# Evacuating and splitting the first four input-projection columns of the MLA mixer around a three-slot staging tag

A Trainium2 kernel in Tile, reviewed for correctness before it was run.

## The reference

~~~python
import jax, jax.numpy as jnp
from jax import lax
import numpy as np
D_MODEL = 2048
BATCH = 1
SEQ = 256
DEPTH = 2
CHUNK = 64
N_META = 16
N_MIXERS = 2
N_MLA = (DEPTH + N_MIXERS - 1) // N_MIXERS
N_LRU = DEPTH // N_MIXERS
MLA_HEADS = 16
Q_LORA = 512
KV_LORA = 512
QK_NOPE = 128
QK_ROPE = 64
V_HEAD = 128
ROPE_THETA = 10000.0
Q_BLOCK = 128
D_RNN = D_MODEL
RNN_BLOCKS = 16
RNN_BW = D_RNN // RNN_BLOCKS
CONV_W = 4
LRU_C = 8.0
D_FF = -(-8 * D_MODEL // (3 * 256)) * 256
RMS_EPS = 1e-6
NEG_BIG = -1e30
kernel_name = 'hybrid_mla_rglru_streaming_trunk'
def rms_norm(x, g):
    xf = x.astype(jnp.float32)
    y = xf * lax.rsqrt(jnp.mean(xf * xf, axis=-1, keepdims=True) + RMS_EPS)
    return (y * g.astype(jnp.float32)).astype(x.dtype)
def chunk_ids(n):
    pos = jnp.arange(n)
    return jnp.where(pos < N_META, 0, 1 + (pos - N_META) // CHUNK)
def apply_rope(x, cos, sin):
    xf = x.astype(jnp.float32)
    x1, x2 = jnp.split(xf, 2, axis=-1)
    out = jnp.concatenate([x1 * cos - x2 * sin, x2 * cos + x1 * sin], axis=-1)
    return out.astype(x.dtype)
def mla_mixer(h, w_in, q_norm, kv_norm, w_uq, w_ukv, w_o):
    B, T, _ = h.shape
    proj = h @ w_in
    c_q, c_kv, k_rope = jnp.split(proj, [Q_LORA, Q_LORA + KV_LORA], axis=-1)
    c_q = rms_norm(c_q, q_norm)
    c_kv = rms_norm(c_kv, kv_norm)
    q = (c_q @ w_uq).reshape(B, T, MLA_HEADS, QK_NOPE + QK_ROPE)
    q_nope, q_rope = jnp.split(q, [QK_NOPE], axis=-1)
    kv = (c_kv @ w_ukv).reshape(B, T, MLA_HEADS, QK_NOPE + V_HEAD)
    k_nope, v = jnp.split(kv, [QK_NOPE], axis=-1)
    pos = jnp.arange(T, dtype=jnp.float32)
    inv_freq = ROPE_THETA ** (-jnp.arange(0, QK_ROPE, 2, dtype=jnp.float32) / QK_ROPE)
    ang = pos[:, None] * inv_freq[None, :]
    cos, sin = jnp.cos(ang), jnp.sin(ang)
    q_rope = apply_rope(q_rope, cos[:, None, :], sin[:, None, :])
    k_rope = apply_rope(k_rope, cos, sin)
    scale = (QK_NOPE + QK_ROPE) ** -0.5
    n_blk = -(-T // Q_BLOCK)
    t_pad = n_blk * Q_BLOCK
    pad = ((0, 0), (0, t_pad - T), (0, 0), (0, 0))
    q_nope = jnp.pad(q_nope, pad)
    q_rope = jnp.pad(q_rope, pad)
    k_chunk = chunk_ids(T)
    q_chunk = chunk_ids(t_pad)
    def attend_block(i):
        s = i * Q_BLOCK
        qn = lax.dynamic_slice_in_dim(q_nope, s, Q_BLOCK, axis=1)
        qr = lax.dynamic_slice_in_dim(q_rope, s, Q_BLOCK, axis=1)
        qc = lax.dynamic_slice_in_dim(q_chunk, s, Q_BLOCK)
        scores = (jnp.einsum('bqhd,bkhd->bhqk', qn, k_nope)
                  + jnp.einsum('bqhd,bkd->bhqk', qr, k_rope)).astype(jnp.float32) * scale
        mask = k_chunk[None, :] <= qc[:, None]
        scores = jnp.where(mask[None, None], scores, NEG_BIG)
        p = jax.nn.softmax(scores, axis=-1).astype(v.dtype)
        return jnp.einsum('bhqk,bkhd->bqhd', p, v)
    out = lax.map(attend_block, jnp.arange(n_blk))
    out = jnp.moveaxis(out, 0, 1).reshape(B, t_pad, MLA_HEADS * V_HEAD)[:, :T]
    return out @ w_o
def rglru_mixer(h, w_in, conv_w, conv_b, w_ga, b_ga, w_gx, b_gx, lam, w_o):
    B, T, _ = h.shape
    xb, yb = jnp.split(h @ w_in, 2, axis=-1)
    yb = jax.nn.gelu(yb, approximate=True)
    xb = lax.conv_general_dilated(
        xb, conv_w[:, None, :], window_strides=(1,), padding=[(CONV_W - 1, 0)],
        dimension_numbers=('NWC', 'WIO', 'NWC'), feature_group_count=D_RNN) + conv_b
    xg = xb.reshape(B, T, RNN_BLOCKS, RNN_BW)
    r = jax.nn.sigmoid(jnp.einsum('btnc,ncd->btnd', xg, w_ga) + b_ga).reshape(B, T, D_RNN)
    i = jax.nn.sigmoid(jnp.einsum('btnc,ncd->btnd', xg, w_gx) + b_gx).reshape(B, T, D_RNN)
    log_a = -LRU_C * r.astype(jnp.float32) * jax.nn.softplus(-lam.astype(jnp.float32))
    a = jnp.exp(log_a)
    b = jnp.sqrt(-jnp.expm1(2.0 * log_a)) * (i * xb).astype(jnp.float32)
    def combine(lhs, rhs):
        a1, b1 = lhs
        a2, b2 = rhs
        return a1 * a2, a2 * b1 + b2
    _, hs = lax.associative_scan(combine, (a, b), axis=1)
    return (hs.astype(h.dtype) * yb) @ w_o
def swiglu(h, w_gu, w_down):
    g, u = jnp.split(h @ w_gu, 2, axis=-1)
    return (jax.nn.silu(g) * u) @ w_down
def setup_inputs(seed: int = 0) -> dict:
    key = jax.random.key(seed)
    ks = jax.random.split(key, 24)
    f32 = jnp.float32
    def dense(k, shape, fan_in):
        return jax.random.normal(k, shape, f32) * (fan_in ** -0.5)
    def gain(k, shape):
        return 1.0 + 0.02 * jax.random.normal(k, shape, f32)
    x = jax.random.normal(ks[0], (BATCH, SEQ, D_MODEL), f32)
    meta_tokens = jax.random.normal(ks[1], (N_META, D_MODEL), f32)
    norm_mix = gain(ks[2], (DEPTH, D_MODEL))
    norm_ffn = gain(ks[3], (DEPTH, D_MODEL))
    norm_final = gain(ks[4], (D_MODEL,))
    mla_w_in = dense(ks[5], (N_MLA, D_MODEL, Q_LORA + KV_LORA + QK_ROPE), D_MODEL)
    mla_q_norm = gain(ks[6], (N_MLA, Q_LORA))
    mla_kv_norm = gain(ks[7], (N_MLA, KV_LORA))
    mla_w_uq = dense(ks[8], (N_MLA, Q_LORA, MLA_HEADS * (QK_NOPE + QK_ROPE)), Q_LORA)
    mla_w_ukv = dense(ks[9], (N_MLA, KV_LORA, MLA_HEADS * (QK_NOPE + V_HEAD)), KV_LORA)
    mla_w_o = dense(ks[10], (N_MLA, MLA_HEADS * V_HEAD, D_MODEL), MLA_HEADS * V_HEAD)
    lru_w_in = dense(ks[11], (N_LRU, D_MODEL, 2 * D_RNN), D_MODEL)
    lru_conv_w = dense(ks[12], (N_LRU, CONV_W, D_RNN), CONV_W)
    lru_conv_b = 0.01 * jax.random.normal(ks[13], (N_LRU, D_RNN), f32)
    lru_w_gate_a = dense(ks[14], (N_LRU, RNN_BLOCKS, RNN_BW, RNN_BW), RNN_BW)
    lru_b_gate_a = 0.01 * jax.random.normal(ks[15], (N_LRU, RNN_BLOCKS, RNN_BW), f32)
    lru_w_gate_x = dense(ks[16], (N_LRU, RNN_BLOCKS, RNN_BW, RNN_BW), RNN_BW)
    lru_b_gate_x = 0.01 * jax.random.normal(ks[17], (N_LRU, RNN_BLOCKS, RNN_BW), f32)
    a_c = jax.random.uniform(ks[18], (N_LRU, D_RNN), f32, 0.9, 0.999)
    a0 = a_c ** (1.0 / LRU_C)
    lru_lambda = jnp.log(a0) - jnp.log1p(-a0)
    lru_w_o = dense(ks[19], (N_LRU, D_RNN, D_MODEL), D_RNN)
    ffn_w_gu = dense(ks[20], (DEPTH, D_MODEL, 2 * D_FF), D_MODEL)
    ffn_w_down = dense(ks[21], (DEPTH, D_FF, D_MODEL), D_FF)
    return {
        'x': x, 'meta_tokens': meta_tokens,
        'norm_mix': norm_mix, 'norm_ffn': norm_ffn, 'norm_final': norm_final,
        'mla_w_in': mla_w_in, 'mla_q_norm': mla_q_norm, 'mla_kv_norm': mla_kv_norm,
        'mla_w_uq': mla_w_uq, 'mla_w_ukv': mla_w_ukv, 'mla_w_o': mla_w_o,
        'lru_w_in': lru_w_in, 'lru_conv_w': lru_conv_w, 'lru_conv_b': lru_conv_b,
        'lru_w_gate_a': lru_w_gate_a, 'lru_b_gate_a': lru_b_gate_a,
        'lru_w_gate_x': lru_w_gate_x, 'lru_b_gate_x': lru_b_gate_x,
        'lru_lambda': lru_lambda, 'lru_w_o': lru_w_o,
        'ffn_w_gu': ffn_w_gu, 'ffn_w_down': ffn_w_down,
    }
def reference(x, meta_tokens, norm_mix, norm_ffn, norm_final,
              mla_w_in, mla_q_norm, mla_kv_norm, mla_w_uq, mla_w_ukv, mla_w_o,
              lru_w_in, lru_conv_w, lru_conv_b, lru_w_gate_a, lru_b_gate_a,
              lru_w_gate_x, lru_b_gate_x, lru_lambda, lru_w_o,
              ffn_w_gu, ffn_w_down):
    B = x.shape[0]
    meta = jnp.broadcast_to(meta_tokens.astype(x.dtype)[None], (B, N_META, D_MODEL))
    h = jnp.concatenate([meta, x], axis=1)
    for layer in range(DEPTH):
        j = layer // N_MIXERS
        hn = rms_norm(h, norm_mix[layer])
        if layer % N_MIXERS == 0:
            mix = mla_mixer(hn, mla_w_in[j], mla_q_norm[j], mla_kv_norm[j],
                            mla_w_uq[j], mla_w_ukv[j], mla_w_o[j])
        else:
            mix = rglru_mixer(hn, lru_w_in[j], lru_conv_w[j], lru_conv_b[j],
                              lru_w_gate_a[j], lru_b_gate_a[j],
                              lru_w_gate_x[j], lru_b_gate_x[j],
                              lru_lambda[j], lru_w_o[j])
        h = h + mix
        h = h + swiglu(rms_norm(h, norm_ffn[layer]), ffn_w_gu[layer], ffn_w_down[layer])
    h = rms_norm(h, norm_final)
    return h[:, N_META:]
_drawn_inputs = setup_inputs
def setup_inputs(seed=0):
    import zlib
    import numpy as np
    out = dict(_drawn_inputs(seed))
    spreads = {}
    factors = {'norm_mix': 4.532,
     'norm_ffn': 2.718,
     'norm_final': 8.177,
     'mla_q_norm': 8.0,
     'mla_kv_norm': 8.0,
     'lru_b_gate_a': 53.694,
     'lru_b_gate_x': 41.494,
     'lru_conv_b': 6.718}
    for name, (base, spread) in spreads.items():
        noise = np.random.default_rng([zlib.crc32(name.encode()), seed]).standard_normal(out[name].shape)
        drawn = base * np.exp(spread * noise) if base else spread * noise
        out[name] = __import__('jax').numpy.asarray(drawn.astype(out[name].dtype))
    for name, factor in factors.items():
        out[name] = (out[name] * factor).astype(out[name].dtype)
    return out
~~~

## The kernel before

This version deadlocked:

~~~text
DeadlockException: Deadlock detected!
Tile cc3_552 (needed by I-553, InstTensorTensor from kernel.py::303) is waiting for a slot of tag 'v' of pool 'apool' (bufs=3); all of that tag's slots are held by cc0_546, cc1_548, cc2_550.
Tile raw15_562 (needed by I-563, InstDMACopy from kernel.py::113) is waiting for a slot of tag 'raw' of pool 'wpool' (bufs=6); all of that tag's slots are held by raw10_407, raw11_409, raw12_417, raw13_441, raw14_518, raw9_405.
If the tiles on a line above must be live at the same time, raise bufs= for their tag or give some of them another tag.
  line 793, in kernel: with tile.TileContext(nc) as tc:
~~~

~~~python
from contextlib import ExitStack
import numpy as np
import concourse.bass as bass
import concourse.tile as tile
from concourse import mybir
from concourse._compat import with_exitstack
F32 = mybir.dt.float32
F32R = mybir.dt.float32r
AF = mybir.ActivationFunctionType
ALU = mybir.AluOpType
P = 128
D = 2048
KD = D // P
SEQ = 256
META = 16
T = SEQ + META
CHUNK = 64
HEADS = 16
LORA = 512
KL = LORA // P
NOPE = 128
ROPE = 64
VH = 128
DFF = 5632
NF = DFF // P
CONV_W = 4
EPS = 1e-6
NEG = -1e30
SCALE = (NOPE + ROPE) ** -0.5
LRU_C = 8.0
FGROUPS = [(0, 16), (16, 32), (32, 44)]
LRU_GROUP = 4
QA, QB, QC = 0, META, META + 2 * CHUNK
VEC = {}
_n = 0
for _name, _w in [("gm0", KD), ("gf0", KD), ("gm1", KD), ("gf1", KD), ("gfin", KD),
                  ("qn", KL), ("kvn", KL), ("cw", CONV_W * KD), ("cb", KD),
                  ("ba", KD), ("bx", KD), ("lam", KD)]:
    VEC[_name] = _n
    _n += _w
NVEC = _n
CST = {}
_n = 0
for _name, _w in [("id", P), ("km", 2)]:
    CST[_name] = (_n, _n + _w)
    _n += _w
NCST = _n
RAW_BUFS = 6
W_BUFS = 6
@with_exitstack
def trunk(ctx: ExitStack, tc: tile.TileContext, a: dict):
    nc = tc.nc
    ctx.enter_context(tc.manual_schedule())
    cpool = ctx.enter_context(tc.tile_pool(name="cpool", bufs=1))
    xpool = ctx.enter_context(tc.tile_pool(name="xpool", bufs=1))
    wpool = ctx.enter_context(tc.tile_pool(name="wpool", bufs=3))
    tmp = ctx.enter_context(tc.tile_pool(name="tmp", bufs=2))
    ps_acc = ctx.enter_context(tc.tile_pool(name="ps_acc", bufs=4, space=bass.MemoryType.PSUM))
    vec = cpool.tile([P, NVEC], F32, name="vec")
    cst = cpool.tile([P, NCST], F32, name="cst")
    ones = cpool.tile([P, P], F32, name="ones")
    nc.gpsimd.memset(ones, 1.0)
    def v(name, i=0, n=1):
        c = VEC[name] + i
        return vec[:, c:c + n]
    def c(name):
        lo, hi = CST[name]
        return cst[:, lo:hi]
    ident = c("id")
    specs = []
    def add(ap, idx, cuts=None):
        base = len(specs)
        for i in idx:
            n = ap.shape[2]
            cc = cuts or (0, n // 2, n)
            for lo, hi in zip(cc, cc[1:]):
                specs.append((ap[i][:, lo:hi], hi - lo))
        return base
    b_win = add(a["w_in"], range(2 * KL + 1))
    b_att = len(specs)
    for j in range(HEADS // 2):
        add(a["w_att"], [j], [P * KL * x for x in (0, 2, 4, 5, 7)])
    b_wo = add(a["w_o"], range(KD))
    def add_ffn(l):
        gb, db = [], []
        for g, (f0, f1) in enumerate(FGROUPS):
            gb.append(add(a["w_gu"], range((l * NF + f0) * 2, (l * NF + f1) * 2)))
            db.append(add(a[f"w_dn{g}"], range(l * KD, (l + 1) * KD)))
        return gb, db
    ffn0 = add_ffn(0)
    b_xb, b_yb = {}, {}
    for n0 in range(0, KD, LRU_GROUP):
        for e, d in enumerate((b_xb, b_yb)):
            for n in range(n0, n0 + LRU_GROUP):
                d[n] = add(a["w_lin"], [2 * n + e])
    b_lo = add(a["w_lo"], range(KD))
    ffn1 = add_ffn(1)
    RAW, W, GATE = {}, {}, {}
    def tt(name, tag=None, bufs=None, n=T, dt=F32, pool=None):
        return (pool or tmp).tile([P, n], dt, tag=tag or name, name=name, bufs=bufs)
    def split(src, xh, xl):
        nc.scalar.copy(xh, src)
        nc.vector.tensor_tensor(xl, src, xh.bitcast(F32), op=ALU.subtract)
    def split_x(src, g, x, lo=0):
        xh, xl = x[0], x[1]
        nc.scalar.activation(xh[:, lo:], src[:, lo:], AF.Copy, scale=g)
        nc.vector.scalar_tensor_tensor(xl[:, lo:], src[:, lo:], g, xh[:, lo:].bitcast(F32),
                                       op0=ALU.mult, op1=ALU.subtract)
    def load(i):
        if i < len(specs):
            ap, n = specs[i]
            RAW[i] = wpool.tile([P, n], F32, tag="raw", name=f"raw{i}", bufs=RAW_BUFS)
            nc.sync.dma_start(out=RAW[i], in_=ap)
    def split_hi(i):
        if i < len(specs):
            W[i] = [wpool.tile([P, specs[i][1]], F32R, tag="wh", name=f"wh{i}", bufs=W_BUFS), None]
            nc.scalar.copy(W[i][0], RAW[i])
    def split_lo(i):
        if i < len(specs):
            wl = W[i][1] = wpool.tile([P, specs[i][1]], F32R, tag="wl", name=f"wl{i}", bufs=W_BUFS)
            nc.vector.tensor_tensor(wl, RAW.pop(i), W[i][0].bitcast(F32), op=ALU.subtract)
    def done(i):
        W.pop(i)
        split_hi(i + W_BUFS)
        split_lo(i + W_BUFS - 1)
        load(i + W_BUFS - 1 + RAW_BUFS)
    def mm3(ps, w, off, xs, ks, first, last, t0=0, both=False):
        wh, wl = w
        for j, k in enumerate(ks):
            x = xs[k]
            lo = (off + j) * P
            if both:
                nc.tensor.matmul(ps, lhsT=wh[:, lo:lo + P], rhs=x.both[:, :, t0:T], start=(k == first), stop=False)
                nc.tensor.matmul(ps[:, :T - t0], lhsT=wl[:, lo:lo + P], rhs=x[0][:, t0:T], start=False,
                                 stop=(k == last))
                continue
            xh, xl = x[0][:, t0:T], x[1][:, t0:T]
            nc.tensor.matmul(ps, lhsT=wh[:, lo:lo + P], rhs=xh, start=(k == first), stop=False)
            nc.tensor.matmul(ps, lhsT=wh[:, lo:lo + P], rhs=xl, start=False, stop=False)
            nc.tensor.matmul(ps, lhsT=wl[:, lo:lo + P], rhs=xh, start=False, stop=(k == last))
    def product(ps, i, xs, nk, t0=0, both=False, between=None):
        out = ps if both else ps[:, :T - t0]
        mm3(out, W[i], 0, xs, range(nk // 2), 0, nk - 1, t0, both)
        done(i)
        if between is not None:
            between()
        mm3(out, W[i + 1], 0, xs, range(nk // 2, nk), 0, nk - 1, t0, both)
    def acc_tile(name):
        return ps_acc.tile([P, 512], F32, tag="acc", name=name)
    class SumSq:
        def __init__(self, name, lo=0):
            self.name, self.lo = name, lo
            self.parts = {}
            self.n = 0
        def add(self, src, e=0):
            lo = self.lo
            square = nc.scalar.square
            if e == 2:
                square = lambda o, i: nc.gpsimd.tensor_tensor(o, i, i, op=ALU.mult)
            if e not in self.parts:
                acc = tt(f"ss{e}_{self.name}", tag="ssacc", bufs=2)
                self.parts[e] = acc[:, lo:]
                square(self.parts[e], src[:, lo:])
            else:
                sq = tt("sq", bufs=2)
                square(sq[:, lo:], src[:, lo:])
                eng = nc.vector if e == 1 else nc.gpsimd
                eng.tensor_tensor(self.parts[e], self.parts[e], sq[:, lo:], op=ALU.add)
            self.n += 1
        def newton(self, var, y, q):
            nc.vector.reciprocal(q, var)
            nc.scalar.activation(y, q, AF.Sqrt)
            nc.vector.tensor_tensor(q, y, y, op=ALU.mult)
            nc.vector.tensor_tensor(q, q, var, op=ALU.mult)
            nc.vector.tensor_scalar(q, q, -0.5, 1.5, op0=ALU.mult, op1=ALU.add)
        def variance(self, out, ps):
            nc.vector.tensor_scalar(out, ps, 1.0 / (self.n * P), EPS, op0=ALU.mult, op1=ALU.add)
        def rstd(self, out, pool, tag):
            lo = self.lo
            ps = pool.tile([P, 512], F32, tag=tag, name=f"ssps_{self.name}")
            accs = list(self.parts.values())
            for i, acc in enumerate(accs):
                nc.tensor.matmul(ps[:, lo:T], lhsT=ones, rhs=acc, start=(i == 0), stop=(i == len(accs) - 1))
            var, y, q = (tt(t, bufs=1)[:, lo:] for t in ("var", "rsy", "rsq"))
            self.variance(var, ps[:, lo:T])
            self.newton(var, y, q)
            nc.vector.tensor_tensor(out[:, lo:], y, q, op=ALU.mult)
        def rstd_soon(self, out, pool, tag):
            lo = self.lo
            NQ = -(-(T - lo) // P)
            NQ += (T - lo) % NQ != 0
            n = (T - lo) // NQ
            ps = pool.tile([P, 512], F32, tag=tag, name=f"ssps_{self.name}")
            accs = list(self.parts.values())
            for j in range(NQ):
                for i, acc in enumerate(accs):
                    nc.tensor.matmul(ps[:n, T + j:T + j + 1], lhsT=acc[:, j * n:(j + 1) * n], rhs=ones[:, 0:1],
                                     start=(i == 0), stop=(i == len(accs) - 1))
            var, y, q = (tt(t, n=4, bufs=1)[:n, :NQ] for t in ("vars", "rsys", "rsqs"))
            self.variance(var, ps[:n, T:T + NQ])
            self.newton(var, y, q)
            nc.vector.tensor_tensor(y, y, q, op=ALU.mult)
            diag = tt("diag", bufs=1)[:n, :NQ * n].rearrange("p (j t) -> p j t", j=NQ)
            nc.vector.tensor_tensor(diag, ident[:n, None, :n].broadcast_to([n, NQ, n]),
                                    y[:, :, None].broadcast_to([n, NQ, n]), op=ALU.mult)
            def end():
                nc.tensor.matmul(ps[:, lo:T], lhsT=ones[:n], rhs=diag, start=True, stop=True)
                nc.scalar.copy(out[:, lo:], ps[:, lo:T])
                return ps[:, lo:T]
            return end
    class Pair:
        def __init__(self, pool, name, tag=None, bufs=None):
            self.both = pool.tile([P, 2, T], F32R, name=name, tag=tag or name, bufs=bufs)
        def __getitem__(self, i):
            return self.both[:, i, :]
    def total(ps):
        low = tt("low", n=SEQ, bufs=2)
        nc.scalar.copy(low, ps[:, SEQ:2 * SEQ])
        return low, ps[:, :SEQ]
    hall = xpool.tile([P, KD, T], F32, name="hall")
    h = [hall[:, k, :] for k in range(KD)]
    X = [Pair(xpool, f"x{k}") for k in range(KD)]
    Y = [Pair(xpool, f"y{k}") for k in range(2 * KL)]
    rstd = xpool.tile([P, T], F32, name="rstd")
    half = KD // 2
    M0 = 3
    for i in range(2 * M0):
        RAW[i] = wpool.tile([P, half * P], F32, tag="raw", name=f"raw{i}", bufs=RAW_BUFS)
        W[i] = [wpool.tile([P, half * P], F32R, tag=t, name=f"{t}{i}", bufs=W_BUFS) for t in ("wh", "wl")]
    nc.sync.dma_start(out=vec, in_=a["vec"])
    parts = [(0, 1), (1, 3), (3, 5), (5, 8), (8, 12), (12, 16)]
    for k0, k1 in parts:
        i, b = divmod(k0, half)
        sl = slice(b * P, (b + k1 - k0) * P)
        nc.sync.dma_start(out=hall[:, k0:k1, :], in_=a["hT"][:, k0:k1, :])
        for j in range(i, 2 * M0, 2):
            nc.sync.dma_start(out=RAW[j][:, sl], in_=specs[j][0][:, sl])
    for i in range(2 * M0, RAW_BUFS):
        load(i)
    nc.sync.dma_start(out=cst, in_=a["cst"])
    warm = acc_tile("warm")
    for i in range(8):
        nc.tensor.matmul(warm[:, :P], lhsT=ones, rhs=ones, start=True, stop=True)
    ss = SumSq("n0")
    LATE = (3, 6, 9, 11, 13, 15)
    first = [acc_tile(f"win{m}") for m in range(M0)]
    for k0, k1 in parts:
        i, b = divmod(k0, half)
        sl = slice(b * P, (b + k1 - k0) * P)
        split(RAW[i][:, sl], W[i][0][:, sl], W[i][1][:, sl])
        for k in range(k0, k1):
            split_x(h[k], v("gm0", k), X[k])
            if k not in LATE:
                ss.add(h[k], 2)
        for j in range(i + 2, 2 * M0, 2):
            split(RAW[j][:, sl], W[j][0][:, sl], W[j][1][:, sl])
        for m in range(M0):
            mm3(first[m][:, :T], W[i + 2 * m], b, X, range(k0, k1), 0, KD - 1)
    for i in range(W_BUFS):
        RAW.pop(i)
        load(i + RAW_BUFS)
    def refill(i):
        W.pop(i)
        split_hi(i + W_BUFS)
        if i:
            split_lo(i + W_BUFS - 1)
            load(i + W_BUFS - 1 + RAW_BUFS)
    refill(0)
    refill(1)
    for k in LATE:
        ss.add(h[k], 1)
    nc.vector.tensor_tensor(ss.parts[2], ss.parts[2], ss.parts.pop(1), op=ALU.add)
    refill(2)
    att = ctx.enter_context(ExitStack())
    apool = att.enter_context(tc.tile_pool(name="apool", bufs=1))
    ps_s = att.enter_context(tc.tile_pool(name="ps_s", bufs=2, space=bass.MemoryType.PSUM))
    CQ, CK = Y[:KL], Y[KL:]
    cst2 = apool.tile([P, 2, T], F32, name="cst2")
    nc.sync.dma_start(out=cst2, in_=a["rope"])
    rstd_q = apool.tile([P, T], F32, name="rstd_q")
    rstd_k = apool.tile([P, T], F32, name="rstd_k")
    cosq = apool.tile([P, T], F32, name="cosq")
    sinq = apool.tile([P, T], F32, name="sinq")
    kr = [apool.tile([P, T], F32, name=f"kr{i}") for i in range(2)]
    krh = apool.tile([P, T], F32R, name="krh")
    krl = [apool.tile([P, T], F32R, name=f"krl{i}") for i in range(2)]
    NST = 3
    mxs = [apool.tile([P, 3], F32, name=f"mxs{i}") for i in range(NST)]
    sms = [apool.tile([P, 3], F32, name=f"sms{i}") for i in range(NST)]
    for t in mxs + sms:
        nc.gpsimd.memset(t, 1.0)
    def rope(ps, cs, sn, out):
        sw = tt("sw", bufs=2, pool=apool)
        nc.scalar.copy(sw[0:64], ps[64:128, :T])
        nc.scalar.copy(sw[64:128], ps[0:64, :T])
        nc.vector.tensor_tensor(out, ps[:, :T], cs, op=ALU.mult)
        nc.gpsimd.tensor_tensor(sw, sw, sn, op=ALU.mult)
        nc.gpsimd.tensor_tensor(out, out, sw, op=ALU.add)
    krs = []
    ssc = {"q": SumSq("cq"), "k": SumSq("ck")}
    def win_out(m, ps):
        cc = tt(f"cc{m}", tag="v", bufs=3, pool=apool)
        nc.vector.tensor_tensor(cc, ps[:, :T], rstd, op=ALU.mult)
        return cc
    def win_split(m, cc):
        which = "q" if m < KL else "k"
        split_x(cc, v("qn" if which == "q" else "kvn", m % KL), Y[m])
        ssc[which].add(cc)
    def win_rope(ps):
        cosk, sink = (tt(t, tag=t[-1], bufs=2, pool=apool) for t in ("cosq", "sink"))
        nc.gpsimd.tensor_tensor(cosk, cst2[:, 0, :], rstd, op=ALU.mult)
        nc.gpsimd.tensor_tensor(sink, cst2[:, 1, :], rstd, op=ALU.mult)
        krf = tt("krf", tag="qr", bufs=2, pool=apool)
        rope(ps, cosk, sink, krf)
        krs.append(krf)
    first.append(acc_tile(f"win{M0}"))
    b = b_win + 2 * M0
    mm3(first[M0][:, :T], W[b], 0, X, range(half), 0, KD - 1)
    end = ss.rstd_soon(rstd, ps_s, "s")
    refill(3)
    mm3(first[M0][:, :T], W[b + 1], 0, X, range(half, KD - 2), 0, KD - 1)
    end()
    mm3(first[M0][:, :T], W[b + 1], half - 2, X, range(KD - 2, KD), 0, KD - 1)
    ccs = [win_out(m, ps) for m, ps in enumerate(first)]
    for m, cc in enumerate(ccs):
        win_split(m, cc)
        if m < 2:
            refill(4 + m)
    done(b)
    done(b + 1)
    for m in range(M0 + 1, 2 * KL + 1):
        ps = acc_tile(f"win{m}")
        b = b_win + 2 * m
        product(ps, b, X, KD)
        if m == 2 * KL:
            end = ssc["k"].rstd_soon(rstd_k, ps_s, "s")
            win_rope(ps)
        else:
            win_split(m, win_out(m, ps))
        done(b + 1)
        if m == KL + 1:
            ssc["q"].rstd(rstd_q, ps_s, "s")
            nc.gpsimd.tensor_tensor(cosq, cst2[:, 0, :], rstd_q, op=ALU.mult)
            nc.gpsimd.tensor_tensor(sinq, cst2[:, 1, :], rstd_q, op=ALU.mult)
    qT, qrT, kT, vT, probs = {}, {}, {}, {}, {}
    def project(hd, w, off, xs, rs, tag, bufs):
        ps = acc_tile(f"{tag}{hd}")
        mm3(ps[:, :T], w, off, xs, range(KL), 0, KL - 1)
        out = tt(f"{tag}{hd}", tag=tag, bufs=bufs, pool=apool)
        if tag == "qr":
            rope(ps, cosq, sinq, out)
        else:
            nc.vector.tensor_tensor(out, ps[:, :T], rs, op=ALU.mult)
        return out
    def two(src, tag, bufs):
        n = src.shape[1]
        ids.append(tag)
        ab = [apool.tile([P, n], F32R, tag=f"{tag}{i}", name=f"{tag}{i}_{len(ids)}", bufs=bufs) for i in range(2)]
        nc.scalar.copy(ab[0], src)
        nc.gpsimd.tensor_tensor(ab[1], src, ab[0].bitcast(F32), op=ALU.subtract)
        return ab
    ids = []
    q2, k2, qr2 = {}, {}, {}
    def two_rope(j):
        src = qrT[j][:, QC:T]
        for e in range(2):
            t = apool.tile([P, T - QC], F32R, tag=f"qq{e}", name=f"qq{e}_{j}", bufs=2)
            nc.scalar.copy(t, src)
            for r in (0, 64):
                own, other = r + 32 * e, r + 32 * (1 - e)
                nc.vector.tensor_tensor(t[other:other + 32], src[own:own + 32], t[own:own + 32].bitcast(F32),
                                        op=ALU.subtract)
            qr2[2 * j + e] = t
    TILES = [(QA, QB), (QB, QC), (QC, T)]
    def scores(hd):
        j, e = divmod(hd, 2)
        ps = ps_s.tile([P, 512], F32, tag="s", name=f"s{hd}")
        out = []
        off = 0
        for q0, q1 in TILES[::-1]:
            rows, nk = q1 - q0, q1
            sc = ps[:rows, off:off + nk]
            off += nk
            out.append(sc)
            if q0 == QC:
                (qh, ql), (kh, kl), qq = q2.pop(hd), k2.pop(hd), qr2.pop(hd)
                prods = [(qh, kh), (qh, kl), (ql, kh), (qq, krh), (qq, krl[e])]
                for i, (l, r) in enumerate(prods):
                    nc.tensor.matmul(sc, lhsT=l, rhs=r, start=(i == 0), stop=(i == len(prods) - 1))
                continue
            nc.tensor.matmul(sc, lhsT=qT[hd][:, q0:q1], rhs=kT[hd][:, :nk], start=True, stop=False)
            nc.tensor.matmul(sc, lhsT=qrT[j][:, q0:q1], rhs=kr[e][:, :nk], start=False, stop=True)
        return out[::-1]
    def softmax_in(hd, sc):
        mx, sm = mxs[hd % NST], sms[hd % NST]
        pr = []
        for i in (2, 1, 0):
            rows, nk = sc[i].shape
            if i:
                blk = sc[i][:CHUNK, nk - CHUNK:nk]
                nc.vector.tensor_scalar(blk, blk, NEG, None, op0=ALU.add)
            nc.vector.reduce_max(mx[:rows, i:i + 1], sc[i], axis=mybir.AxisListType.X)
        nc.vector.tensor_scalar(mx, mx, -SCALE, None, op0=ALU.mult)
        for i in (2, 1, 0):
            rows, nk = sc[i].shape
            p = apool.tile([P, nk], F32, tag=f"p{i}", name=f"p{i}_{hd}", bufs=2)
            nc.scalar.activation(p[:rows], sc[i], AF.Exp, bias=mx[:rows, i:i + 1], scale=SCALE,
                                 accum_out=sm[:rows, i:i + 1])
            pr.append(p)
        probs[hd] = pr[::-1]
    def softmax_out(hd):
        sm = sms[hd % NST]
        nc.vector.reciprocal(sm, sm)
        for i, (q0, q1) in enumerate(TILES):
            rows = q1 - q0
            p = probs[hd][i]
            nc.vector.tensor_scalar(p[:rows], p[:rows], sm[:rows, i:i + 1], None, op0=ALU.mult)
    def transposes(hd):
        pa, pb, pc = probs.pop(hd)
        vv = vT.pop(hd)
        t1 = ps_s.tile([P, 512], F32, tag="t1", name=f"t1_{hd}", bufs=1)
        t2 = ps_s.tile([P, 512], F32, tag="t2", name=f"t2_{hd}", bufs=1)
        def tr(out, in_):
            n = in_.shape[0]
            nc.tensor.transpose(out, in_, ident[:n, :n])
        tr(t1[:, 0:128], vv[:, QB:QC])
        tr(t2[:, 0:128], vv[:, QC:T])
        tr(t2[:META, 128:256], vv[:, QA:QB])
        tr(t1[:, 128:256], pb[:, QB:QC])
        tr(t1[:, 256:384], pc[:, QB:QC])
        tr(t1[:, 384:512], pc[:, QC:T])
        tr(t2[:META, 256:384], pb[:, QA:QB])
        tr(t2[:META, 384:512], pc[:, QA:QB])
        ta = acc_tile(f"pv{hd}")
        tr(ta[:META, 384:384 + META], pa[:META, QA:QB])
        s1 = apool.tile([P, 512], F32, tag="s1", name=f"s1_{hd}", bufs=2)
        s2 = apool.tile([P, P], F32, tag="s2", name=f"s2_{hd}", bufs=2)
        s3 = apool.tile([META, P + T], F32, tag="s3", name=f"s3_{hd}", bufs=2)
        nc.scalar.copy(s3[:, 0:P], t2[:META, 128:256])
        nc.scalar.copy(s3[:, P + QB:P + T], t2[:META, 256:512])
        nc.scalar.copy(s2, t2[:, 0:128])
        nc.scalar.copy(s1, t1)
        nc.scalar.copy(s3[:, P:P + QB], ta[:META, 384:384 + META])
        return ta, s1, s2, s3
    def pv(hd, st):
        ps, s1, s2, s3 = st
        nc.tensor.matmul(ps[:, QA:T], lhsT=s3[:, 0:P], rhs=s3[:, P:P + T], start=True, stop=False)
        nc.tensor.matmul(ps[:, QB:T], lhsT=s1[:, 0:128], rhs=s1[:, 128:384], start=False, stop=False)
        nc.tensor.matmul(ps[:, QC:T], lhsT=s2, rhs=s1[:, 384:512], start=False, stop=True)
        split(ps[:, :T], X[hd][0], X[hd][1])
    for step in range(HEADS):
        j, e = divmod(step, 2)
        iq, ik = b_att + 4 * j + 2 * e, b_att + 4 * j + 2 * e + 1
        st = None
        if step >= 2:
            st = transposes(step - 2)
        if step >= 1:
            softmax_in(step - 1, scores(step - 1))
        qT[step] = project(step, W[iq], 0, CQ, rstd_q, "q", 2)
        q2[step] = two(qT[step][:, QC:T], "q2", 2)
        if step >= 1:
            softmax_out(step - 1)
        if e == 0:
            qrT[j] = project(j, W[iq], KL, CQ, None, "qr", 2)
        if step == 0:
            end()
            krf, rest = krs[0], tt("krr", tag="k", bufs=2, pool=apool)
            nc.scalar.copy(krh, krf)
            for i in range(2):
                nc.scalar.activation(kr[i], krf, AF.Copy, scale=c("km")[:, i:i + 1])
            nc.gpsimd.tensor_tensor(rest, krf, krh.bitcast(F32), op=ALU.subtract)
            for i in range(2):
                nc.gpsimd.tensor_scalar(krl[i], rest, c("km")[:, i:i + 1], None, op0=ALU.mult)
        done(iq)
        kT[step] = project(step, W[ik], 0, CK, rstd_k, "k", 2)
        k2[step] = two(kT[step], "k2", 2)
        if e == 0:
            two_rope(j)
        if st is not None:
            pv(step - 2, st)
        vT[step] = project(step, W[ik], KL, CK, rstd_k, "v", 3)
        done(ik)
    half = HEADS // 2
    st = transposes(HEADS - 2)
    softmax_in(HEADS - 1, scores(HEADS - 1))
    pend = [acc_tile(f"lr{b_wo}_{m}") for m in range(2)]
    def part(m, k0, k1):
        i = b_wo + 2 * m + k0 // half
        mm3(pend[m][:, :T], W[i], k0 % half, X, range(k0, k1), 0, HEADS - 1)
    part(0, 0, half)
    done(b_wo)
    softmax_out(HEADS - 1)
    pv(HEADS - 2, st)
    part(0, half, HEADS - 2)
    st = transposes(HEADS - 1)
    part(1, 0, half)
    pv(HEADS - 1, st)
    part(1, half, HEADS - 2)
    part(0, HEADS - 2, HEADS)
    part(1, HEADS - 2, HEADS)
    att.close()
    bpool = ctx.enter_context(tc.tile_pool(name="bpool", bufs=2))
    ps_x = ctx.enter_context(tc.tile_pool(name="ps_x", bufs=4, space=bass.MemoryType.PSUM))
    for k in range(2 * KL, KD):
        Y.append(Pair(bpool, f"y{k}", bufs=1))
    def linear_residual(base, xs, nk, gname, out, ss_, lo, pend=()):
        for m in range(KD):
            b = base + 2 * m
            if m < len(pend):
                ps, both = pend[m], False
            else:
                ps = acc_tile(f"lr{base}_{m}")
                both = lo > 0 and not (out is None and m == KD - 1)
                product(ps, b, xs, nk, lo, both)
            if both:
                low, high = total(ps)
                nc.gpsimd.tensor_tensor(h[m][:, lo:], low, h[m][:, lo:], op=ALU.add)
                nc.vector.tensor_tensor(h[m][:, lo:], high, h[m][:, lo:], op=ALU.add)
            else:
                nc.vector.tensor_tensor(h[m][:, lo:], ps[:, :T - lo], h[m][:, lo:], op=ALU.add)
            if out is not None:
                split_x(h[m], v(gname, m), out[m], lo=lo)
            if ss_ is not None:
                last = out is None and m == KD - 1
                ss_.add(h[m], 1 if last else 0)
                if out is None and not last:
                    nc.scalar.activation(h[m][:, lo:], h[m][:, lo:], AF.Copy, scale=v(gname, m))
            if m < len(pend):
                done(b if m else b + 1)
            if m >= len(pend) or m:
                done(b + 1)
    ss = SumSq("f0")
    linear_residual(b_wo, X, HEADS, "gf0", Y, ss, 0, pend)
    def ffn(bases, ss_, gnext, out, lo):
        gb, db = bases
        for g, (f0, f1) in enumerate(FGROUPS):
            for i in range(f1 - f0):
                b = gb[g] + 4 * i
                ps = acc_tile(f"g{b}")
                product(ps, b, Y, KD, lo, lo > 0)
                if g == 0 and i == 0:
                    ss_.rstd(rstd, ps_x, "gate")
                gs = tt("gs", tag="ys", bufs=4, pool=bpool)
                sl = tt("sl", tag="sg0", bufs=4, pool=bpool)
                if lo:
                    low, high = total(ps)
                    nc.vector.tensor_tensor(gs[:, lo:], high, low, op=ALU.add)
                    nc.gpsimd.tensor_tensor(gs[:, lo:], gs[:, lo:], rstd[:, lo:], op=ALU.mult)
                else:
                    nc.vector.tensor_tensor(gs, ps[:, :T], rstd, op=ALU.mult)
                nc.scalar.activation(sl[:, lo:], gs[:, lo:], AF.Silu)
                nc.gpsimd.tensor_tensor(sl[:, lo:], sl[:, lo:], rstd[:, lo:], op=ALU.mult)
                done(b + 1)
                ps = acc_tile(f"u{b}")
                product(ps, b + 2, Y, KD, lo, lo > 0)
                hid = tt("hid", tag="sg1", bufs=4, pool=bpool)
                if lo:
                    low, high = total(ps)
                    nc.vector.tensor_tensor(hid[:, lo:], high, low, op=ALU.add)
                    nc.vector.tensor_tensor(hid[:, lo:], hid[:, lo:], sl[:, lo:], op=ALU.mult)
                else:
                    nc.vector.tensor_tensor(hid, ps[:, :T], sl, op=ALU.mult)
                split(hid[:, lo:], X[i][0][:, lo:], X[i][1][:, lo:])
                done(b + 3)
            last = g == len(FGROUPS) - 1
            nss = SumSq(f"n{db[g]}", lo) if last else None
            linear_residual(db[g], X, f1 - f0, gnext if last else None, out if last else None, nss, lo)
        return nss
    c8 = cpool.tile([P, KD], F32, name="c8")
    nc8 = cpool.tile([P, KD], F32, name="nc8")
    def decay_rates():
        z = tt("z", n=KD, bufs=1)
        e1 = tt("e1", n=KD, bufs=1)
        e2 = tt("e2", n=KD, bufs=1)
        sp = tt("sp", n=KD, bufs=1)
        nc.vector.tensor_scalar(z, v("lam", 0, KD), -1.0, None, op0=ALU.mult)
        nc.scalar.activation(e1, z, AF.Abs)
        nc.scalar.activation(e1, e1, AF.Exp, scale=-1.0)
        nc.vector.tensor_scalar(e2, e1, 2.0, None, op0=ALU.add)
        nc.vector.reciprocal(e2, e2)
        nc.vector.tensor_tensor(e1, e1, e2, op=ALU.mult)
        nc.vector.tensor_tensor(e2, e1, e1, op=ALU.mult)
        NT = 9
        nc.vector.tensor_scalar(sp, e2, 1.0 / (2 * NT + 1), 1.0 / (2 * NT - 1), op0=ALU.mult, op1=ALU.add)
        for i in range(NT - 2, -1, -1):
            nc.vector.tensor_tensor(sp, sp, e2, op=ALU.mult)
            nc.vector.tensor_scalar(sp, sp, 1.0 / (2 * i + 1), None, op0=ALU.add)
        nc.vector.tensor_tensor(sp, sp, e1, op=ALU.mult)
        nc.vector.tensor_scalar(z, z, 0.0, None, op0=ALU.max)
        nc.vector.scalar_tensor_tensor(sp, sp, 2.0, z, op0=ALU.mult, op1=ALU.add)
        nc.vector.tensor_scalar(c8, sp, LRU_C, None, op0=ALU.mult)
        nc.vector.tensor_scalar(nc8, sp, -LRU_C, None, op0=ALU.mult)
    decay_rates()
    ss = ffn(ffn0, ss, "gm1", Y, 0)
    LO = META
    xcs, xsp, sig, yss, a2 = {}, {}, {}, {}, {}
    pads = [bpool.tile([P, T + CONV_W - 1], F32, name=f"pad{i}", bufs=1) for i in range(2)]
    for t in pads:
        nc.gpsimd.memset(t[:, :CONV_W - 1], 0.0)
    def conv(n, ps):
        xb = pads[n % 2]
        nc.vector.tensor_tensor(xb[:, CONV_W - 1:], ps[:, :T], rstd, op=ALU.mult)
        xc = tt(f"xc{n}", tag="xc", bufs=4, pool=bpool)
        nc.scalar.activation(xc, xb[:, CONV_W - 1:], AF.Identity, scale=v("cw", (CONV_W - 1) * KD + n),
                             bias=v("cb", n))
        for i in range(CONV_W - 1):
            nc.vector.scalar_tensor_tensor(xc, xb[:, i:i + T], v("cw", i * KD + n), xc, op0=ALU.mult, op1=ALU.add)
        xcs[n] = xc
    def gate_load(n):
        if n < KD:
            RAW["gate", n] = wpool.tile([P, 2 * P], F32, tag="gr", name=f"gr{n}", bufs=3)
            nc.sync.dma_start(out=RAW["gate", n], in_=a["w_gate"][n])
    def gate_split(n):
        GATE[n] = [wpool.tile([P, 2 * P], F32R, tag=t, name=f"{t}{n}", bufs=2) for t in ("gh", "gl")]
        split(RAW.pop(("gate", n)), *GATE[n])
    def conv_split(n):
        xsp[n] = [tt(f"{t}{n}", tag=t, dt=F32R, pool=bpool) for t in ("xch", "xcl")]
        split(xcs[n], *xsp[n])
    def gates(n):
        (xch, xcl), (gh, gl) = xsp.pop(n), GATE.pop(n)
        out = []
        for e, bname in enumerate(("ba", "bx")):
            ps = ps_x.tile([P, 512], F32, tag="gate", name=f"gate{n}_{e}")
            lo = e * P
            nc.tensor.matmul(ps[:, :T], lhsT=gh[:, lo:lo + P], rhs=xch, start=True, stop=False)
            nc.tensor.matmul(ps[:, :T], lhsT=gh[:, lo:lo + P], rhs=xcl, start=False, stop=False)
            nc.tensor.matmul(ps[:, :T], lhsT=gl[:, lo:lo + P], rhs=xch, start=False, stop=True)
            s = tt(f"sg{e}_{n}", tag=f"sg{e}", bufs=4, pool=bpool)
            nc.scalar.activation(s, ps[:, :T], AF.Sigmoid, bias=v(bname, n))
            out.append(s)
        nc.gpsimd.tensor_tensor(out[1], out[1], xcs[n], op=ALU.mult)
        sig[n] = out
    def tanhs(ns):
        for n in ns:
            nc.scalar.activation(xcs[n], sig[n][0], AF.Tanh, scale=c8[:, n:n + 1])
    def exps(ns):
        for n in ns:
            nc.scalar.activation(sig[n][0], sig[n][0], AF.Exp, scale=nc8[:, n:n + 1])
        for n in ns:
            a2[n] = tt(f"a2_{n}", tag="a2", bufs=4, pool=bpool)
            nc.gpsimd.tensor_tensor(a2[n], sig[n][0], sig[n][0], op=ALU.mult)
    def powers(ns):
        for n in ns:
            nc.vector.scalar_tensor_tensor(xcs[n], a2[n], 1.0, xcs[n], op0=ALU.add, op1=ALU.mult)
    def roots(ns):
        for n in ns:
            nc.scalar.activation(xcs[n], xcs[n], AF.Sqrt)
    def scans(ns):
        for n in ns:
            nc.vector.tensor_tensor(sig[n][1], xcs[n], sig[n][1], op=ALU.mult)
            nc.vector.tensor_tensor_scan(xcs[n], sig[n][0], sig[n][1], 0.0, op0=ALU.mult, op1=ALU.add)
    def merge(ns, eng):
        for n in ns:
            nc.scalar.activation(yss[n][:, LO:], yss[n][:, LO:], AF.Gelu_apprx_tanh)
            eng.tensor_tensor(yss[n][:, LO:], yss[n][:, LO:], xcs[n][:, LO:], op=ALU.mult)
    def out_split(ns):
        for n in ns:
            split(yss[n][:, LO:], X[n][0][:, LO:], X[n][1][:, LO:])
    ends = []
    gate_load(0)
    gate_load(1)
    for n0 in range(0, KD, LRU_GROUP):
        ns = range(n0, n0 + LRU_GROUP)
        for slot in range(2 * LRU_GROUP):
            n = n0 + slot % LRU_GROUP
            left = slot < LRU_GROUP
            ps = acc_tile(f"{'xb' if left else 'yb'}{n}")
            i = (b_xb if left else b_yb)[n]
            def between(slot=slot):
                if n0 + slot == 0:
                    ends.append(ss.rstd_soon(rstd, ps_x, "gate"))
                if 2 <= slot < 2 + LRU_GROUP:
                    gates(n0 + slot - 2)
                if slot == LRU_GROUP + 1:
                    tanhs(ns)
                if slot == LRU_GROUP + 2:
                    powers(ns)
                if slot == LRU_GROUP + 3:
                    scans(ns)
                    merge(ns[:-1], nc.gpsimd)
            both = not left and slot < 2 * LRU_GROUP - 1
            product(ps, i, Y, KD, 0 if left else LO, both, between)
            if 1 <= slot <= LRU_GROUP:
                conv_split(n - 1 if left else n0 + LRU_GROUP - 1)
            if n == 0 and left:
                ends.pop()()
            if left:
                conv(n, ps)
                gate_load(n + 2)
                gate_split(n)
            else:
                yss[n] = ys = tt(f"ys{n}", tag="ys", bufs=4, pool=bpool)
                if both:
                    low, high = total(ps)
                    nc.vector.tensor_tensor(ys[:, LO:], high, low, op=ALU.add)
                    nc.gpsimd.tensor_tensor(ys[:, LO:], ys[:, LO:], rstd[:, LO:], op=ALU.mult)
                else:
                    nc.vector.tensor_tensor(ys[:, LO:], ps[:, :SEQ], rstd[:, LO:], op=ALU.mult)
            if slot == LRU_GROUP + 1:
                exps(ns)
            if slot == LRU_GROUP + 2:
                roots(ns)
            if slot == LRU_GROUP + 3:
                out_split(ns[:-1])
                merge(ns[-1:], nc.vector)
                out_split(ns[-1:])
            done(i + 1)
    ss = SumSq("f1", LO)
    linear_residual(b_lo, X, KD, "gf1", Y, ss, LO)
    ss = ffn(ffn1, ss, "gfin", None, LO)
    scale = ss.rstd_soon(rstd, ps_x, "gate")()
    m = KD - 1
    nc.scalar.activation(h[m][:, LO:], h[m][:, LO:], AF.Copy, scale=v("gfin", m))
    cuts = [0, 1, 3, 6, 9, 12, 16]
    for q, (k0, k1) in enumerate(zip(cuts, cuts[1:])):
        ot = wpool.tile([P, k1 - k0, SEQ], F32, tag="raw", name=f"ot{q}", bufs=RAW_BUFS)
        eng, r = (nc.vector, scale) if q != 4 else (nc.gpsimd, rstd[:, LO:])
        eng.tensor_tensor(ot, hall[:, k0:k1, LO:], r[:, None, :].broadcast_to([P, k1 - k0, SEQ]), op=ALU.mult)
        nc.sync.dma_start(out=a["out"][:, k0:k1, :], in_=ot)
def _tiles(w, cols):
    k = w.shape[0] // P
    w = w[:, cols] if cols is not None else w
    m = w.shape[1] // P
    return np.ascontiguousarray(w.reshape(k, P, m, P).transpose(2, 1, 0, 3).reshape(m, P, k * P))
def _cols(x):
    return x.reshape(-1, P).T
def _rope():
    pos = np.arange(T, dtype=np.float32)
    inv = (np.float32(10000.0) ** (-np.arange(0, ROPE, 2, dtype=np.float32) / np.float32(ROPE))).astype(np.float32)
    ang = (pos[None, :] * inv[:, None]).astype(np.float32)
    j = np.arange(P) % 32
    sign = np.where(np.arange(P) < 64, np.float32(-1), np.float32(1))
    return np.stack([np.cos(ang)[j], np.sin(ang)[j] * sign[:, None]], 1).astype(np.float32)
def _constants():
    cst = np.zeros((P, NCST), np.float32)
    cst[:, slice(*CST["id"])] = np.eye(P, dtype=np.float32)
    km = ((np.arange(P) // 32) % 2)
    lo, hi = CST["km"]
    cst[:, lo] = km == 0
    cst[:, lo + 1] = km == 1
    return cst
def _pack(i):
    hT = np.concatenate([i["meta_tokens"], i["x"][0]], 0).T.reshape(KD, P, T).transpose(1, 0, 2)
    vec = np.concatenate(
        [_cols(i["norm_mix"][0]), _cols(i["norm_ffn"][0]), _cols(i["norm_mix"][1]), _cols(i["norm_ffn"][1]),
         _cols(i["norm_final"]), _cols(i["mla_q_norm"][0]), _cols(i["mla_kv_norm"][0]),
         _cols(i["lru_conv_w"][0].reshape(-1)), _cols(i["lru_conv_b"][0]),
         _cols(i["lru_b_gate_a"][0].reshape(-1)), _cols(i["lru_b_gate_x"][0].reshape(-1)),
         _cols(i["lru_lambda"][0])], 1)
    kr = 2 * LORA + np.arange(ROPE)
    dup = np.concatenate([kr[:32], kr[:32], kr[32:], kr[32:]])
    win_cols = np.concatenate([np.arange(2 * LORA), dup])
    uq = []
    hw = NOPE + ROPE
    for j in range(HEADS // 2):
        a_, b_ = 2 * j * hw, (2 * j + 1) * hw
        ra, rb = a_ + NOPE + np.arange(ROPE), b_ + NOPE + np.arange(ROPE)
        uq += [a_ + np.arange(NOPE), np.concatenate([ra[:32], rb[:32], ra[32:], rb[32:]]), b_ + np.arange(NOPE)]
    uq = _tiles(i["mla_w_uq"][0], np.concatenate(uq)).reshape(HEADS // 2, 3, P, KL * P)
    ukv = _tiles(i["mla_w_ukv"][0], None).reshape(HEADS // 2, 4, P, KL * P)
    att = np.concatenate([uq[:, :2], ukv[:, :2], uq[:, 2:], ukv[:, 2:]], 1)
    att = att.transpose(0, 2, 1, 3).reshape(HEADS // 2, P, 7 * KL * P)
    ga = i["lru_w_gate_a"][0]
    gx = i["lru_w_gate_x"][0]
    gate = np.stack([ga, gx], 1).transpose(0, 2, 1, 3).reshape(KD, P, 2 * P)
    lin = i["lru_w_in"][0].reshape(D, 2, KD, P).transpose(0, 2, 1, 3).reshape(D, 2 * D)
    gu, dn = [], [[], [], []]
    for l in range(2):
        gu.append(_tiles(i["ffn_w_gu"][l].reshape(D, 2, NF, P).transpose(0, 2, 1, 3).reshape(D, 2 * DFF), None))
        for g, (f0, f1) in enumerate(FGROUPS):
            dn[g].append(_tiles(i["ffn_w_down"][l][f0 * P:f1 * P], None))
    out = {
        "hT": hT, "vec": vec, "cst": _constants(), "rope": _rope(),
        "w_in": _tiles(i["mla_w_in"][0], win_cols),
        "w_att": att,
        "w_o": _tiles(i["mla_w_o"][0], None),
        "w_gu": np.concatenate(gu), "w_lin": _tiles(lin, None), "w_gate": gate,
        "w_lo": _tiles(i["lru_w_o"][0], None),
    }
    for g in range(3):
        out[f"w_dn{g}"] = np.concatenate(dn[g])
    return {k: np.ascontiguousarray(x) for k, x in out.items()}
def kernel(**inputs):
    import concourse.bacc as bacc
    from concourse.bass_utils import run_bass_kernel_spmd
    nc = bacc.Bacc("TRN2", target_bir_lowering=False, num_devices=1)
    packed = _pack({k: np.asarray(x) for k, x in inputs.items()})
    arrays, aps = {}, {}
    for name, x in packed.items():
        arrays[f"in_{name}"] = x
        aps[name] = nc.dram_tensor(f"in_{name}", x.shape, mybir.dt.from_np(x.dtype), kind="ExternalInput").ap()
    aps["out"] = nc.dram_tensor("out_0", (P, KD, SEQ), F32, kind="ExternalOutput").ap()
    with tile.TileContext(nc) as tc:
        trunk(tc, aps)
    r = run_bass_kernel_spmd(nc, [arrays], core_ids=[0])
    got = np.asarray(r.results[0]["out_0"])
    return np.ascontiguousarray(got.transpose(2, 1, 0).reshape(1, SEQ, D))
~~~

## The change

The first four output columns of `w_in` accumulate in four PSUM banks while the RMS factor is still being computed, and are then scaled by `rstd` into SBUF and split into high and low parts for the next projections. The previous order evacuated all four columns before splitting any, while the staging tag `v` has three slots. The new order evacuates three, splits column 0, evacuates the fourth into the slot column 0 gives back, and then carries on splitting and refilling weights. No buffer is added.

~~~diff
--- before.py
+++ after.py
@@ -320,11 +320,13 @@
     refill(3)
     mm3(first[M0][:, :T], W[b + 1], 0, X, range(half, KD - 2), 0, KD - 1)
     end()
     mm3(first[M0][:, :T], W[b + 1], half - 2, X, range(KD - 2, KD), 0, KD - 1)
-    ccs = [win_out(m, ps) for m, ps in enumerate(first)]
-    for m, cc in enumerate(ccs):
-        win_split(m, cc)
+    ccs = [win_out(m, first[m]) for m in range(M0)]
+    for m in range(M0 + 1):
+        win_split(m, ccs[m])
+        if m == 0:
+            ccs.append(win_out(M0, first[M0]))
         if m < 2:
             refill(4 + m)
     done(b)
     done(b + 1)
~~~

## The check

The check is the build for the chip, then a run in the instruction-level simulator with its race detector on. The run must end, and the outputs must be finite and agree with the reference within bounds. The ways it can end:

A. it passes
B. a data race: two accesses to the same memory (SBUF, PSUM or DRAM) that nothing orders, a PSUM bank conflict among them
C. a semaphore race: a wait that different increments can meet, or an increment or clear that is not ordered with a wait and can change what the wait sees
D. deadlock or hang: instructions wait on each other for ever, whether the build finds the cycle, the simulator stops, or the run times out
E. NaN or inf turns up in an output or on the way
F. wrong values: finite, but they differ from the reference by more than the check allows
G. a read of memory that was never written or still holds another tile's data, or an access out of bounds
H. the build refuses the kernel: no space, an operand or instruction that the hardware rules do not allow, or a check of the builder such as low-precision accumulation
I. the chip stops the program with an error

## The review, before the run

**Slots of tag `v` (bufs=3).** This is where the earlier version stopped.
- The trip is now cc0, cc1, cc2, then `win_split(0)`, then cc3.
- cc0 has three readers: the ScalarE copy and the VectorE `scalar_tensor_tensor` in `split_x`, and the ScalarE square in `ssc["q"].add`. All three are emitted before cc3's first write, so VectorE waits only on earlier work.
- Those ScalarE instructions sit behind `split_hi(9)` and the `rstd` copy in `end()`. Neither needs any VectorE work that comes after cc2.
- Later users fit: cc4 takes cc1's slot, cc5 cc2's, cc6 cc3's, cc7 cc4's. In attention, v of step s needs head s-3, which was transposed at step s-1.
- `ccs` still references cc0. Release follows accesses, not Python references; `qT` likewise keeps every head on a two-slot tag.

**Square written by `win_split(0)`.** `ssacc` has two slots, taken by ss2_n0 and ss1_n0. ss1_n0 was last read by the VectorE add that pops part 1, so ss0_cq gets that slot. ss0_ck gets ss2_n0's slot, last read by the column matmuls of `rstd_soon`. Both reads are already emitted.

**Raw and weight ring.** The second reported wait, raw15 on raw9, was a consequence: `split_lo(9)` stood behind the stuck cc3 on VectorE.
- `refill(1)`: hi 7, lo 6, load 12.
- `refill(2)`: hi 8, lo 7, load 13.
- `refill(3)`: hi 9, lo 8, load 14.
- `refill(4)`: hi 10, lo 9, load 15.
- `refill(5)`: hi 11, lo 10, load 16.
- `done(6)`: hi 12, lo 11, load 17.
- Each load n reuses raw n-6, whose last reader is the `split_lo` just before it.
- wh6 to wh11 reuse wh0 to wh5, last read in the opening loop. wh12 reuses wh6 after column 3's matmuls. The refills still run exactly once for indices 4 and 5.

**PSUM.** `acc` has four banks: warm, win0, win1, win2. win3 takes warm's bank. win4 needs win0, which `win_out(0, ...)` has read. `ps_s` uses two `s` banks plus t1 and t2, eight in all. The `end()` matmul writes an `s` bank, so it cannot clear the open win3 group. The four column sums at T to T+3 are single matmuls with `start=True`, so the bank-wide clearing of written-bits in the Trainium skill's PSUM page does no harm.

**Indices.** `ccs` has three entries when m=0 begins and four before m=3. Column 3 maps to `Y[3]` with `qn` index 3. Its weight offsets are 0 for k=8..13 and 6 for k=14,15, and the stop falls at k=15.

**RMS factor.** T=272 gives NQ=4 and n=68, covering all columns exactly. The sum holds ten GpSimd and six late squares, so `self.n` is 16 and the divisor 2048. `rstd` is written by `end()` before any `win_out`.

**Space.** By count, the pools alive with `apool` need about 204 KiB per partition, and those with `bpool` about 206 KiB, against roughly 208 usable. The edit adds no tile. The earlier build had already placed cc0 to cc2 in `apool`.

**Rest of the kernel.** The attention tags q, k, qr, p and s reuse slots only after readers from earlier steps. The mask blocks match the chunk rule: the first 64 rows of each 128-row query tile lose the last 64 keys. The LRU identity tanh(x)(1+exp(-2x)) equals -expm1(-2x). Values are unchanged by the reordering.

Least trust goes to the code after this point: the earlier build stopped before scheduling it, so a later slot wait would appear only now. Tracing the attention and `w_o` tail found no cycle: two `pend` banks plus pv14 and pv15 make four `acc` banks.

A 0.88, B 0.02, C 0.01, D 0.04, E 0.01, F 0.02, G 0.005, H 0.01, I 0.005.

Forecast: A.

## The result

The version passed the check.

## Why

**The cycle in the earlier version.** In code order, `ccs = [win_out(m, ps) for m, ps in enumerate(first)]` wrote cc0, cc1, cc2 and then cc3, all with `nc.vector.tensor_tensor`. The reads of cc0 in `win_split(0)` came after all four. Tag `v` has `bufs=3`, so cc3's write needed the slot of an earlier tile.

One reader of cc0 is the VectorE `scalar_tensor_tensor` in `split_x`, behind cc3's write on the same engine. cc3 waited for cc0's release, and that release waited for an instruction behind cc3. The tool's line says the same: cc3_552 waits, and cc0_546, cc1_548 and cc2_550 hold the slots.

**What the change moves.** The order is now cc0, cc1, cc2, `win_split(0)`, then `ccs.append(win_out(M0, first[M0]))`. All readers of cc0 precede cc3's write: the ScalarE copy, the VectorE `scalar_tensor_tensor` and the ScalarE square. Tile's release of cc0 depends on those accesses and orders them before the new write. The Python list `ccs` still names cc0, but that reference holds no slot.

**The second line of the message.** In code order, `refill(4)` stood after cc3's write. It emits `split_hi(10)`, `split_lo(9)` and `load(15)`. raw15 takes raw9's slot, whose last reader is `split_lo(9)` on VectorE, behind the stuck write. The change touches no weight ring and no `bufs=`, yet the build no longer stops. raw15 was therefore a consequence, not a second shortage.

**Other places that had to hold.**
- Refills: `if m < 2:` still runs `refill(4)` and `refill(5)` once each. Without `refill(5)`, `split_hi(11)` would be missing, and `split_lo(11)` in `done(6)` would find no `W[11]`.
- PSUM: win4 takes win0's bank, whose reader `win_out(0)` comes earlier. The `end()` matmul writes a bank of `ps_s`, so it leaves win3's open accumulation in `ps_acc` alone.
- Scale: `end()` writes `rstd` before any `win_out`.
- Values: the squares of columns 0 to 3 still enter `ssc["q"]` in that order, so the reordering changes no arithmetic.

**Slips that would break it (not run).** Appending cc3 before `win_split(0)` restores the old cycle. Looping over `range(M0)` would leave `Y[3]` unwritten, and `project` would read it.

**What decides, and what stays open.** The two versions differ only in this order; one deadlocked and the other passed, which pins the cause well. The body of `manual_schedule()` is not printed. That VectorE keeps code order here is inferred from the earlier deadlock, because a scheduler free to lift the split of cc0 above cc3's write would have escaped it. `bufs=4` for tag `v` was not run. The pass gives no margin for space or accuracy, and nothing shown gives the speed of the new order.

## On a chip

The Trainium skill's page on ScalarE activation LUTs gives `Sqrt` a loose error budget and advises measuring it. `newton` refines its root, but `roots` uses `AF.Sqrt` as it comes, and nothing shown says how closely the simulator models that table or the `F32R` matmuls, so accuracy on a chip stays open.

## The review in hindsight

The forecast was right. The deciding step was listing the new trip of tag `v` and placing all three readers of cc0 before cc3's first write: "All three are emitted before cc3's first write, so VectorE waits only on earlier work." It then checked that the ScalarE readers stood behind nothing that needs later VectorE work, which closes that cross-engine route to another cycle.

It also read the raw15 line of the old message as a consequence of the stuck cc3 and supported that with the refill indices. The pass agrees, since the weight ring was not changed.

Its least trust went to the code after this point, which the earlier build had not shown to be schedulable. That was a fair place for the remaining doubt. The tracing of attention and the `w_o` tail is brief, and the LRU and FFN slot counts are not written out, so for those parts the pass is stronger evidence than the review.

## What to carry to other kernels

When several tiles of one tag are produced in a batch, compare the batch with `bufs=` and find every reader of the tile whose slot is reused. If any of them is behind the waiting write on the same engine, the schedule keeps that order and no other slot of the tag can come free, the build deadlocks; moving those reads ahead of the write can cure it with no extra buffer. When a deadlock message lists several tiles, check whether the release that one wait needs stands behind another wait on an engine before enlarging both pools.
